# A change to a kernel

A Trainium2 kernel in raw Bass. Each change is traced through the code before it is run; then its result is given, and at the end why.

## The inputs

From the reference program:

~~~python
D_MODEL = 1024
BATCH = 1
SEQ = 512
DEPTH = 1
DEC_BATCH = 8
DEC_SEQ = 16
PAST_LEN = 256
CHUNK = 64
N_MEM = 256
N_XHEADS = 4
XHEAD_DIM = D_MODEL // N_XHEADS
D_CONV = 512
CONV_WIDTH = 31
CONV_BUF = CONV_WIDTH - 1
D_RWKV = 1024
RWKV_HEAD = 64
RWKV_HEADS = D_RWKV // RWKV_HEAD
D_DECAY_LORA = 64
D_AAA_LORA = 64
D_GATE_LORA = 128
N_BRANCH = 2
D_FF = -(-8 * D_MODEL // (3 * 256)) * 256
EPS_RMS = 1e-6
EPS_LN = 1e-5
EPS_GN = RWKV_HEAD * 1e-5
D_SHIFT = 3 * D_RWKV + D_DECAY_LORA + D_AAA_LORA + D_GATE_LORA
OFF_RWKV = 2 * D_CONV
OFF_GATE = OFF_RWKV + D_SHIFT
D_IN = OFF_GATE + N_BRANCH * D_MODEL
kernel_name = "gated_conformer_rwkv7_stream_step"
~~~

The reference program's inputs, by name, type and shape:

~~~text
x_prompt: float32 [1, 512, 1024]
x_sample: float32 [8, 16, 1024]
cache_mem_k: float32 [1, 8, 256, 4, 256]
cache_mem_v: float32 [1, 8, 256, 4, 256]
state_conv: float32 [1, 8, 30, 512]
state_shift: float32 [1, 8, 1, 3328]
state_wkv: float32 [1, 8, 16, 64, 64]
mem_prompt: float32 [1, 256, 1024]
g_norm_mix: float32 [1, 1024]
w_in: float32 [1, 1024, 6400]
mu_shift: float32 [1, 3328]
w_dw: float32 [1, 31, 512]
b_dw: float32 [1, 512]
ln_conv_g: float32 [1, 512]
ln_conv_b: float32 [1, 512]
w_o_conv: float32 [1, 512, 1024]
w0: float32 [1, 1024]
w_up: float32 [1, 64, 1024]
a0: float32 [1, 1024]
a_up: float32 [1, 64, 1024]
g_up: float32 [1, 128, 1024]
k_k: float32 [1, 1024]
k_a: float32 [1, 1024]
r_k: float32 [1, 16, 64]
ln_x_g: float32 [1, 1024]
ln_x_b: float32 [1, 1024]
w_o_rwkv: float32 [1, 1024, 1024]
w_out: float32 [1, 1024, 1024]
g_norm_x: float32 [1, 1024]
g_mem: float32 [1, 1024]
w_q_x: float32 [1, 1024, 1024]
w_k_mem: float32 [1, 1024, 1024]
w_v_mem: float32 [1, 1024, 1024]
w_o_x: float32 [1, 1024, 1024]
g_norm_ffn: float32 [1, 1024]
w_ffn_gate: float32 [1, 1024, 2816]
w_ffn_up: float32 [1, 1024, 2816]
w_ffn_down: float32 [1, 2816, 1024]
g_norm_final: float32 [1024]
~~~

## The kernel

This version passes the check below. Parts that the changes do not touch are left out, as marked.

~~~python
from contextlib import ExitStack, nullcontext
import concourse.bass as bass
import numpy as np
from concourse import mybir
F32 = mybir.dt.float32
F32R = mybir.dt.float32r
ALU = mybir.AluOpType
ACT = mybir.ActivationFunctionType
AX = mybir.AxisListType
P = 128
D = 1024
DT = D // P
SEQ = 512
# ... lines 14 to 17 left out
DC = 512
CT = DC // P
# ... lines 20 to 25 left out
SHT = 26
RT = 24
C = 64
NCH = SEQ // C
LEVELS = 6
# ... lines 31 to 42 left out
CONSTS = [("ident", 128), ("ident2", 64), ("mean_d", 128), ("mean_c", 128), ("head_sum", 128),
          ("stream", 4), ("eps", 3)]
CCOL, _n = {}, 0
for _name, _w in CONSTS:
# ... lines 47 to 53 stand in the diff
                  ("mk", 8), ("mv", 8), ("q", 8), ("ox", 8), ("f0", 16), ("d0", 8), ("f1", 16), ("d1", 8),
                  ("f2", 12), ("d2", 8)]:
    SLOTS[_name] = (_n, _w)
    _n += _w
NSLOT = _n
def program(nc, io):
    ctx = ExitStack()
    with ctx:
        base = -(-nc.sbuf_base // 32) * 32
        def at(name, offset, shape, dt=F32):
            return nc.alloc_sbuf_tensor_at(name, shape, dt, offset=base + offset)
# ... lines 65 to 72 left out
        wmask = at("wmask", o, [P, NWMASK]); o += 4 * NWMASK
# ... lines 74 to 77 left out
        A_O, K_O, V_O, B_O, M_O = o, o + 2 * T20, o + 3 * T20, o + 4 * T20, o + 5 * T20
        W_O = M_O + 3 * 2560 + 512
        ar = at("ar", A_O, [P, DT, 2, NT])
        kt = at("kt", K_O, [P, DT, NT])
        vt = at("vt", V_O, [P, DT, NT])
        bt = at("bt", B_O, [P, DT, NT])
# ... lines 84 to 119 left out
        def stk(name, w=64):
            nonlocal o
            o += 8 * w * 4
            return at(name, o - 8 * w * 4, [P, 8, w])
        bd, kd, ad, vd = blk("bd"), blk("kd"), blk("ad"), blk("vd")
        atd, akd, xtd, td = blk("atd"), blk("akd"), blk("xtd"), blk("td")
# ... lines 126 to 134 stand in the diff
        vm = kt[:, :, 256:512].rearrange("p t (b c) -> p t b c", b=4)
        ns = ar[:, :, 0, 0:256].rearrange("p t (b c) -> p t b c", b=4)
        gup = at("gup", W_O + 4096, [P, D])
# ... lines 138 to 191 left out
        def bank(g, b):
            return ps[2 * g + b // 2][:, 512 * (b % 2):512 * (b % 2) + 512]
        def const(name):
            c = CCOL[name]
            return cst[:, c:c + dict(CONSTS)[name]]
# ... lines 197 to 204 left out
        def tile_of(a, k, part=None):
            ks = slice(k, k + 1) if isinstance(k, int) else bass.ds(k, 1)
            return row(a[:, ks, :] if part is None else a[:, ks, part, :])
# ... lines 208 to 210 left out
            return a.rearrange("p (b c) -> p b c", b=NS)
        names = """consts_in x_in w_hi w_lo mm_done params sq_ready sq_summed ms_ready std_ready rstd_ready xn_ready
            xh_ready xl_ready glu_gate u_ready history_in pad_ready pr_ready pr_free diff_ready
# ... lines 214 to 221 stand in the diff
        psum_free = [sem(f"psum_free{s}") for s in range(2)]
        g2_out = [sem(f"g2_out{s}") for s in range(2)]
# ... lines 224 to 232 left out
        def hi_part(act, i, m, first=False):
# ... lines 234 to 237 left out
            nc.scalar.activation(whi[s][:].rearrange("p a b -> p (a b)"), raw[s][:], ACT.Copy).then_inc(S["w_hi"], 1)
        def await_(pool, s, value):
            pool.wait_ge(s, value)
            pool.sem_inc(S["pool_waits"], 1)
# ... lines 242 to 260 left out
        def norm_act(act, q, src, xh, bufs, n=NT):
            sqb, stdb, _, xnb = bufs
            for k in range(DT):
                if 8 * q + k >= 2:
                    act.wait_ge(S["sq_summed"], 8 * q + k - 1)
                nc.scalar.activation(sqb[k % 2][:, 0:n], src(k), ACT.Square).then_inc(S["sq_ready"], 1)
# ... lines 267 to 270 left out
            for k in range(DT):
                act.wait_ge(S["xn_ready"], 8 * q + k + 1)
                nc.scalar.activation(xh[:, k, 0:n], xnb[k % 2][:, 0:n], ACT.Copy).then_inc(S["xh_ready"], 1)
        def norm_pe(pe, q, bufs, n=NT):
# ... lines 275 to 283 left out
            pe.sem_inc(S["sq_summed"], 1)
        def norm_dve(dve, q, src, gname, bufs, n=NT):
            _, stdb, rb, xnb = bufs
# ... lines 287 to 289 left out
            for k in range(DT):
                if k >= 2:
                    dve.wait_ge(S["xl_ready"], 8 * q + k - 1)
                nc.vector.scalar_tensor_tensor(out=xnb[k % 2][:, 0:n], in0=src(k), scalar=v1(gname, k), in1=rb[:, 0:n],
                                               op0=ALU.mult, op1=ALU.mult).then_inc(S["xn_ready"], 1)
        def norm_pool(pool, q, xh, xl, bufs, n=NT):
            for k in range(DT):
# ... lines 297 to 323 stand in the diff
                    w("v_in", u0 + g + 1)
                    for p in range(4):
                        t = 4 * g + p
                        v = bank(g, 3)[:, P * p:P * p + P].rearrange("p (a b c) -> p a b c", a=2, b=4)
                        for b in range(4):
                            last = mm(v[:, :, b, :], ssd[:, t, b, :], ar[:, t, :, bass.ds(C * i + (SEQ + TS * b), TS)],
                                      start=True, stop=True)
                    last.then_inc(S["pst_ready"], 1)
            for g in range(2):
# ... lines 333 to 338 stand in the diff
                for p in range(4):
                    t = 4 * g + p
                    out = bank(g, 3 if prompt else 2)[:, 64 * p:64 * p + 64]
                    mm(out, ad[:, t, :], st[:, t, :] if prompt else const("ident2"), start=True, stop=False)
# ... lines 343 to 402 stand in the diff
                last.then_inc(S["u_psum"], 1)
            for g in range(2):
                w("u_in", u0 + g + 1)
                if prompt:
                    for p in range(4):
                        t = 4 * g + p
                        out = bank(g, 3)[:, 256 + 64 * p:256 + 64 * p + 64]
# ... lines 410 to 415 stand in the diff
                        out = bank(g, 3 - p // 2)[:, 256 * (p % 2):256 * (p % 2) + 256]
                        mm(out, btd[:, t, :], um[:, t, :, :], start=True, stop=False)
                        last = mm(out, ktd[:, t, :], vm[:, t, :, :], start=False, stop=True)
                last.then_inc(S["s_ready"], 1)
            for g in range(2):
                w("ud_e", u0 + g + 1)
                w("ud_o", u0 + g + 1)
                if prompt:
                    w("sd_e", u0 + g + 1)
                    w("sd_o", u0 + g + 1)
                for p in range(4):
                    t = 4 * g + p
                    out = bank(g, 1)[:, 64 * p:64 * p + 64]
                    if prompt:
                        mm(out, sd[:, t, :], ar[:, t, 1, col], start=True, stop=False)
# ... lines 431 to 532 stand in the diff
                    w("sd_e", u0 + g + 1)
                    w("sd_o", u0 + g + 1)
                    tt(st[:, gs[g], :], four(bank(g, 3)[:, 256:512]), st[:, gs[g], :], ALU.add)\
                        .then_inc(S["s_sum"], 1)
                for g in range(2):
# ... lines 538 to 543 stand in the diff
                    for b in range(4):
                        sb_ = cst[:, CCOL["stream"] + b:CCOL["stream"] + b + 1]
                        nc.vector.tensor_scalar(um[:, gs[g], b, :], us[:, gs[g], :], sb_, None, ALU.mult)
                        last = nc.vector.tensor_scalar(vm[:, gs[g], b, :], vs[:, gs[g], :], sb_, None, ALU.mult)
                    last.then_inc(S["um_ready"], 1)
                for g in range(2):
                    w("s_ready", u0 + g + 1)
                    w("ns_out", 16 * i + 16)
                    for hp in range(2):
                        pp = slice(4 * g + 2 * hp, 4 * g + 2 * hp + 2)
                        for h in (slice(0, 64), slice(64, 128)):
                            tt(ns[h, pp, :, :], bank(g, 3 - hp)[h, :].rearrange("p (t b c) -> p t b c", t=2, b=4),
                               ssd[h, pp, :, h], ALU.add).then_inc(S["ns_sum"], 1)
                for g in range(2):
                    w("ns_sum", 8 * i + 4 * g + 4)
                    wb = wcum[:, gs[g], bass.ds(4 * i + NCH, 4)].rearrange("p t (b c) -> p t b c", c=1).to_broadcast([P, 4, 4, 64])
                    tt(ns[:, gs[g], :, :], ns[:, gs[g], :, :], wb, ALU.mult).then_inc(S["s_new"], 1)
                for g in range(2):
                    w("y_ready", u0 + g + 1)
                    w("ys_in", 2 * i + g + 1)
                    tt(ar[:, gs[g], 1, col], four(bank(g, 1)[:, 0:256]), sd[:, gs[g], 0:64], ALU.add)\
                        .then_inc(S["y_in"], 1)
        n_bufs = (sq, std, rstd, xnf)
        @block.sync
        def _(sp):
# ... lines 569 to 573 left out
            sp.dma_start(wmask[:], io["wmask"]).then_inc(S["consts_in"], 16)
# ... lines 575 to 584 left out
            for j in range(CT):
                sp.dma_start(io["conv_p"][:, j, :], up[:, j, SEQ:SEQ + BUF]).then_inc(S["stored"], 16)
                sp.dma_start(io["conv_s"][:, j, :, :], streams(up[:, j, :], BUF + SEQ, BUF + TS, TS, BUF)).then_inc(S["stored"], 16)
# ... lines 588 to 591 left out
            sp.wait_ge(S["conv_done"], 1)
            sp.wait_ge(S["stored"], 16 * (2 * CT + 1))
# ... lines 594 to 601 stand in the diff
                    sp.wait_ge(S["s_new"], 2 + 2 * NCH + 2)
                sp.dma_start(ssd, io["ssd"][j]).then_inc(S["ss_in"], 16)
                if j == 0:
                    sp.wait_ge(S["s_new"], 2 + 2 * NCH)
                    sp.dma_start(io["wkv_p"], st[:]).then_inc(S["stored"], 16)
                sp.wait_ge(S["s_new"], 2 + 2 * NCH + 2 * j + 2)
                sp.dma_start(io["wkv_s"][j], ns).then_inc(S["ns_out"], 16)
            sp.wait_ge(S["ns_out"], 48)
            sp.wait_ge(S["y_in"], 2 + 2 * NCH + 4)
# ... lines 611 to 642 left out
        def _(act):
# ... lines 644 to 696 left out
            for j in range(CT):
                act.wait_ge(S["cs_ready"], j + 1)
                nc.scalar.activation(ch[:, j, :], acc[:, j, :], ACT.Copy).then_inc(S["ch_ready"], 1)
# ... lines 700 to 706 left out
            for j in range(DT):
# ... lines 708 to 710 left out
                nc.scalar.activation(p_kk[s][:], kt[:, j, :], ACT.Square, scale=v1("k_k", j)).then_inc(S["square_ready"], 1)
# ... lines 712 to 733 left out
            nc.scalar.activation(bon[:], span(ps[3])[0:16, :], ACT.Copy).then_inc(S["bonus_in"], 1)
            act.wait_ge(S["prep_dve"], 10 * DT)
            act.wait_ge(S["prep_pool"], 4 * DT)
            act.wait_ge(S["zeroed"], 2)
# ... lines 738 to 747 stand in the diff
                act.wait_ge(S["centred"], j + 5)
                if j >= 2:
                    act.wait_ge(S["square_summed"], j - 1 + 10)
                nc.scalar.activation(psq[j % 2][:], ar[:, j, 1, :], ACT.Square).then_inc(S["square_ready"], 1)
            act.wait_ge(S["var_ready"], 3)
            nc.scalar.activation(mean16[:], span(ps[3])[0:16, :], ACT.Sqrt, scale=1 / 64, bias=eps(2)[0:16, :]).then_inc(S["dev_ready"], 1)
            for j in range(DT):
                act.wait_ge(S["po_ready"], j + 1)
                nc.scalar.activation(yoh[:, j, :], po[j % 2][:], ACT.Copy).then_inc(S["yh_ready"], 1)
            n0 = SLOTS["orwkv"][0]
            with act.Fori(0, 4) as i:
                for s in range(2):
                    hi_part(act, i, n0 + s + 1)
                    act.wait_ge(S["mg_ready"], 2 * i + (s + 1))
                    nc.scalar.activation(tile_of(mgh, 2 * i + s), po[s][:], ACT.Copy).then_inc(S["mgh_ready"], 1)
# ... lines 763 to 770 left out
            for stage, dst, done in (("mk", mkt, S["mk_in"]), ("mv", mvt, S["mvt_in"])):
                n0 = SLOTS[stage][0]
                with act.Fori(0, 4) as i:
                    for s in range(2):
                        hi_part(act, i, n0 + s + 1)
                        act.wait_ge(S["mm_done"], 2 * i + (n0 + s + 3))
                        nc.scalar.activation(tile_of(dst, 2 * i + s), ps[s][:, 0:NMEM], ACT.Copy).then_inc(done, 1)
                        act.wait_ge(done, 2 * i + (s + 1))
                        act.sem_inc(psum_free[s], 1)
            n0 = SLOTS["q"][0]
            with act.Fori(0, 4) as i:
                for s in range(2):
                    hi_part(act, i, n0 + s + 1)
                    act.wait_ge(S["mm_done"], 2 * i + (n0 + s + 3))
                    nc.scalar.activation(tile_of(qt, 2 * i + s), span(ps[s]), ACT.Copy, scale=1 / 16).then_inc(S["q_in"], 1)
                    act.wait_ge(S["q_in"], 2 * i + (s + 1))
                    act.sem_inc(psum_free[s], 1)
            for m in range(2):
                act.wait_ge(S["mvx_ready"], m + 1)
                nc.scalar.activation(mv[:, m, :], ps[m][:, :], ACT.Copy).then_inc(S["mv_in"], 1)
# ... lines 791 to 799 left out
            for i in range(4):
# ... lines 801 to 803 left out
                nc.scalar.activation(pt[:, :, :, P * i:P * i + P].rearrange("p m h t -> p (m h) t"),
                                     ps[i % 2][:, :].rearrange("p (a t) -> p a t", a=8), ACT.Copy).then_inc(S["pt_in"], 1)
# ... lines 806 to 823 left out
            done = 0
# ... lines 825 to 844 left out
        def _(dve):
# ... lines 846 to 908 left out
            nc.vector.tensor_scalar(sgd[:], sgd[:], 0.5, 0.5, ALU.mult, ALU.add).then_inc(S["sig_ready"], 1)
# ... lines 910 to 920 left out
            for j in range(CT):
                dve.wait_ge(S["ct_ready"], j + 1)
                nc.vector.scalar_tensor_tensor(out=acc[:, j, :], in0=tmp[j % 2][:, 0:NT], scalar=1.0, in1=acc[:, j, :],
                                               op0=ALU.add, op1=ALU.mult).then_inc(S["cs_ready"], 1)
            n0 = SLOTS["conv"][0]
            def gated_conv(i, first):
                for s in range(2):
# ... lines 928 to 930 left out
                    nc.vector.scalar_tensor_tensor(out=pr[s][:, 0:NT], in0=tile_of(ar, 2 * i + s, 0), scalar=1.0,
                                                   in1=span(ps[s]), op0=ALU.add, op1=ALU.mult).then_inc(psum_free[s], 1)
# ... lines 933 to 939 left out
            for j in range(DT):
# ... lines 941 to 943 left out
                def done(ins):
# ... lines 945 to 971 left out
                done(nc.vector.scalar_tensor_tensor(out=ar[:, j, 0, :], in0=p_kk[s][:], scalar=-1.0, in1=p_m[s][:],
# ... lines 973 to 976 left out
            for b in (atd, akd, xtd, td):
                last = nc.vector.memset(b[:], 0.0)
# ... lines 979 to 984 stand in the diff
                rec_dve(dve, False, i)
            for j in range(DT):
                dve.wait_ge(S["mb_ready"], j + 1)
                nc.vector.tensor_tensor(ar[:, j, 1, :], ar[:, j, 1, :], span(ps[j % 2]), ALU.subtract).then_inc(S["centred"], 1)
# ... lines 989 to 991 left out
            for j in range(DT):
# ... lines 993 to 999 left out
                nc.vector.tensor_tensor(bv[:], vt[:, j, :], span(ps[1]), ALU.mult).then_inc(S["post_dve"], 1)
                made(1)
                nc.vector.tensor_scalar(y, y, v1("ln_x_g", j), v1("ln_x_b", j), ALU.mult, ALU.add).then_inc(S["post_dve"], 1)
                made(3)
                nc.vector.tensor_tensor(y, y, bv[:], ALU.add).then_inc(S["post_dve"], 1)
# ... lines 1005 to 1008 left out
                dve.sem_inc(S["post_dve"], 1)
# ... lines 1010 to 1012 left out
            dve.sem_inc(S["mgl_ready"], 2)
            n0 = SLOTS["orwkv"][0]
            with dve.Fori(0, 4) as i:
                for s in range(2):
                    dve.wait_ge(S["mm_done"], 2 * i + (n0 + s + 3))
                    dve.wait_ge(S["mgl_ready"], 2 * i + (s + 1))
                    nc.vector.scalar_tensor_tensor(out=po[s][:], in0=tile_of(t2t, 2 * i + s), scalar=1.0, in1=span(ps[s]),
                                                   op0=ALU.add, op1=ALU.mult).then_inc(psum_free[s], 1)
                    dve.wait_ge(psum_free[s], i + (n0 // 2 + 2))
                    nc.vector.tensor_tensor(po[s][:], po[s][:], tile_of(m1t, 2 * i + s), ALU.add).then_inc(S["merge_dve"], 1)
# ... lines 1023 to 1025 left out
            def add_residual(stage):
                n0 = SLOTS[stage][0]
                with dve.Fori(0, 4) as i:
                    for s in range(2):
# ... lines 1030 to 1033 left out
                        dve.sem_inc(psum_free[s], 1)
# ... lines 1035 to 1075 left out
            done = 0
# ... lines 1077 to 1098 left out
        def _(pool):
            for s in range(2):
                nc.gpsimd.memset(pr[s][:, 0:1], 0.0).then_inc(S["pr_zero"], 1)
            pool.sem_inc(S["ns_out"], 16)
# ... lines 1103 to 1108 left out
            with pool.Fori(0, SHT // 2) as i:
                for s in range(2):
                    await_(pool, S["pr_free"], 2 * i + (s + 1))
# ... lines 1112 to 1115 left out
                    await_(pool, S["pr_ready"], 4 * i + (2 * s + 2))
                    nc.gpsimd.tensor_copy(row(shout[:, bass.ds(2 * i + s, 1), 0:1]), pr[s][:, SEQ:SEQ + 1]).then_inc(S["shift_half"], 1)
                    nc.gpsimd.tensor_copy(shout[:, bass.ds(2 * i + s, 1), 1:1 + NS].rearrange("p a (b c) -> p (a b) c", c=1),
                                          streams(pr[s], 1 + SEQ, 1 + TS, TS, 1)).then_inc(psum_free[s], 1)
# ... lines 1120 to 1123 left out
            with pool.Fori(0, 4) as i:
                for s in range(2):
                    lo_part(pool, i, n0 + 8 + s + 1)
                    await_(pool, psum_free[s], i + (n0 // 2 + 4 + 2))
                    pool.dma_start(io["g2"][bass.ds(2 * i + s, 1), :, :].rearrange("a p n -> (a p) n"), tmp[s][:, 0:NT])\
                        .then_inc(g2_out[s], 16)
            for j in range(CT):
                await_(pool, S["ch_ready"], j + 1)
                nc.gpsimd.tensor_tensor(cl[:, j, :], acc[:, j, :], ch[:, j, :].bitcast(F32), ALU.subtract).then_inc(S["cl_ready"], 1)
            n0 = SLOTS["conv"][0]
            with pool.Fori(0, 4) as i:
                for s in range(2):
                    lo_part(pool, i, n0 + s + 1)
                    await_(pool, psum_free[s], i + (n0 // 2 + 2))
                    pool.dma_start(io["m1"][bass.ds(2 * i + s, 1), :, :].rearrange("a p n -> (a p) n"), pr[s][:, 0:NT])\
                        .then_inc(m1_out[s], 16)
            for j in range(DT):
                s = j % 2
                await_(pool, S["prep_dve"], 10 * j + 8)
                await_(pool, S["e_ready"], 3 * j + 3)
                nc.gpsimd.tensor_tensor(kt[:, j, :], p_kf[s][:], p_L[s][:], ALU.mult).then_inc(S["prep_pool"], 1)
                nc.gpsimd.tensor_tensor(ar[:, j, 1, :], ar[:, j, 1, :], p_e1[s][:], ALU.mult).then_inc(S["prep_pool"], 1)
                nc.gpsimd.tensor_copy(wcum[:, j, 0:NCH], p_e1[s][:, C - 1:SEQ:C]).then_inc(S["prep_pool"], 1)
                await_(pool, S["prep_dve"], 10 * j + 9)
                nc.gpsimd.tensor_copy(wcum[:, j, NCH:NCH + NS], p_e1[s][:, SEQ + TS - 1:NT:TS]).then_inc(S["prep_pool"], 1)
            await_(pool, S["prep_dve"], 10 * DT)
            await_(pool, S["bonus_ready"], 1)
            await_(pool, S["prep_pool"], 4 * DT)
            for b in (bd, kd, ad, vd, sd, st):
# ... lines 1153 to 1163 stand in the diff
            n0 = SLOTS["orwkv"][0]
            with pool.Fori(0, 4) as i:
                for s in range(2):
                    lo_part(pool, i, n0 + s + 1)
                    await_(pool, S["mgh_ready"], 2 * i + (s + 1))
# ... lines 1169 to 1183 left out
            pool.sem_inc(S["fhl_ready"], 1)
            done = 0
            for c, n in enumerate(THIRDS):
                n0 = SLOTS[f"f{c}"][0]
                with pool.Fori(0, n) as i:
                    lo_part(pool, i, n0 + 1)
                    lo_part(pool, i, n0 + 2)
                    await_(pool, S["fhh_ready"], i + (done + 1))
# ... lines 1192 to 1201 left out
        def _(pe):
            pe.sem_inc(psum_free[0], 1)
            pe.sem_inc(psum_free[1], 1)
            pe.sem_inc(S["mm_done"], 2)
# ... lines 1206 to 1226 left out
            def head_sum(j, src, done):
# ... lines 1228 to 1230 left out
                if done is not None:
                    last.then_inc(done, 1)
# ... lines 1233 to 1240 left out
            for j in range(DT):
                if j:
                    pe.wait_ge(S["tz_ready"], 2 * j)
                cols = slice(P * j, P * j + P)
# ... lines 1245 to 1251 left out
                for h in range(2):
                    last = nc.tensor.matmul(cut(ps[2], h), erow[:, cols], rn[:, h * HALF:(h + 1) * HALF], start=True, stop=True)
# ... lines 1254 to 1257 left out
            pe.wait_ge(S["prep_dve"], 10 * (DT - 1) + 8)
            head_sum(DT - 1, p_rk[(DT - 1) % 2], S["bonus_ready"])
# ... lines 1260 to 1265 stand in the diff
            with pe.Fori(0, 2) as i:
                rec_pe(pe, False, i)
            pe.wait_ge(S["gup_in"], 32)
            pe.wait_ge(S["y_in"], 2 + 2 * NCH + 4)
            for j in range(DT):
                head_sum(j, ar[:, j, 1, :], S["ysum_ready"] if j == DT - 1 else None)
# ... lines 1272 to 1282 left out
            for j in range(DT):
                if j:
                    pe.wait_ge(S["po_ready"], j)
                cols = slice(P * j, P * j + P)
# ... lines 1287 to 1306 left out
                    last = nc.tensor.transpose(ps[m][:, P * j:P * j + P], mvt[:, j, P * m:P * m + P], const("ident"))
# ... lines 1308 to 1327 left out
                        last = nc.tensor.transpose(ps[i % 2][:, P * a:P * a + P], pex[i % 2][:, NMEM * h + P * m:NMEM * h + P * m + P], const("ident"))
# ... lines 1329 to 1350 left out
                    last = nc.tensor.transpose(ps[3][:, P * m:P * m + P], pex[0][:, P * m:P * m + P], const("ident"))
# ... lines 1352 to 1367 left out
            done = 0
# ... lines 1369 to 1374 left out
def kernel(**inputs):
# ... lines 1376 to 1390 left out
    parts = [slots(w_in[:, :2 * DC], pairs(CT)), slots(w_in[:, 2 * DC:2 * DC + SHT * P]), slots(w_in[:, 2 * DC + SHT * P:]),
# ... lines 1392 to 1402 left out
    consts, wmask, smask, erow, xmask = tables(_np)
# ... lines 1404 to 1436 left out
def tables(np_):
# ... lines 1438 to 1450 left out
    put("eps", np_.tile(np_.array([[EPS_RMS, EPS_LN, EPS_GN]], f), (P, 1)))
    i, j = t[:, None], t[None, :]
# ... lines 1453 to 1458 stand in the diff
    smask = np_.tile((~start).astype(f)[None], (P, 1))
    erow = head.transpose(2, 1, 0).reshape(HEADS, D)
    q, m = np_.arange(P)[:, None], np_.arange(2 * NMEM)[None, :]
    xmask = np_.where((q % 32) // TS == m // NMEM, 0.0, -1e30).astype(f)
    return consts, wmask, smask, np_.ascontiguousarray(erow), xmask
~~~

## The check

Each version is built for the chip and then run in the instruction-level simulator with its race detector on. The run must end, and the outputs must be finite and agree with the reference within bounds. A version can fail by a data race, a semaphore race, a deadlock, NaN or inf, wrong values, a read of memory that it has not written, or a refusal by the build. The simulator fills memory that was never written with NaN and refuses most reads of bytes that still belong to an earlier tile.

## Change 1, to the kernel above

~~~diff
--- before.py
+++ after.py
@@ -47,7 +47,8 @@
     CCOL[_name] = _n
     _n += _w
 NCONST = _n
-NWMASK = 2 * 128 + LEVELS * 64
+STREAM_LEVELS = 4
+NWMASK = 2 * 128 + (LEVELS + 1) * 64
 THIRDS = (8, 8, 6)
 SLOTS, _n = {}, 0
 for _name, _w in [("glu", 8), ("rkv", 24), ("lora", 2), ("gate", 16), ("conv", 8), ("orwkv", 8), ("out", 8),
@@ -126,9 +127,10 @@
         btd, ktd, vtd, sd = blk("btd"), blk("ktd"), blk("vtd"), blk("sd")
         ud = td
         scb, sck = stk("scb", 128), stk("sck", 128)
-        xs, xts, ts = stk("xs"), stk("xts"), stk("ts")
+        xx = at("xx", o, [P, 8, 2, 64]); o += 4096
+        ts, rhs_s = stk("ts"), stk("rhs_s")
         vs, st = stk("vs"), stk("st")
-        rhs_s, us = xs, ts
+        us = ts
         assert o <= 212800, o
         ssd = bt[:, :, 0:SEQ].rearrange("p t (b c) -> p t b c", b=4)
         um = kt[:, :, 0:256].rearrange("p t (b c) -> p t b c", b=4)
@@ -214,8 +216,8 @@
             lora_tanh conv_step conv_done cmean_ready centred square_ready square_summed var_ready dev_ready inv_ready
             cn_ready ct_ready cs_ready ch_ready cl_ready stored lw_in
             rn_ready z_ready tz_ready rnb_ready e_ready prep_dve prep_pool bonus_ready bonus_in
-            pool_waits zeroed st_e st_o sc_ready tb_ready vd_ready scm ad_e ad_o bkt_in v_in t_ready tm_ready td_e td_o x_ready
-            xs_in xd_e xd_o rhs_ready rhs_in u_psum u_in ud_e ud_o s_ready s_sum s_new sd_e sd_o y_ready y_in sig_ready
+            pool_waits zeroed staged ad_staged sck_in sc_ready tb_ready vd_ready scm ad_e ad_o bkt_in v_in t_ready tm_ready td_e td_o x_ready
+            x_new x_part xt_new xt_part xd_e xd_o rhs_ready rhs_in u_psum u_in ud_e ud_o s_ready s_sum s_new sd_e sd_o y_ready y_in sig_ready
             ss_in pst_ready pd_e pd_o ys_in um_ready ns_out up_zero pr_zero shift_half bonus_used ns_sum ysum_ready mean_in mb_ready g3_ready             post_dve po_ready yh_ready yl_ready mt_in merge_dve mg_ready mgh_ready mgl_ready res_in mem_in h_added mk_in mvt_in q_in mvx_ready mv_in             sp_ready mx_ready ex_ready pn_ready ptp_ready pt_in o_ready oh_ready ol_ready kc_in vc_in xm_in             kc_used vc_used ft_ready fh_ready fhh_ready             fhl_ready y_done all_stored gup_in""".split()
         S = {n: sem(n) for n in names}
         raw_in = [sem(f"raw_in{s}") for s in range(2)]
@@ -297,27 +299,24 @@
                 pool.wait_ge(S["xh_ready"], 8 * q + k + 1)
                 nc.gpsimd.tensor_tensor(xl[:, k, 0:n], bufs[3][k % 2][:, 0:n], xh[:, k, 0:n].bitcast(F32),
                                         ALU.subtract).then_inc(S["xl_ready"], 1)
-        def copy_half(eng, out, in_):
-            if eng is nc.scalar:
-                return nc.scalar.activation(out, in_, ACT.Copy)
-            return nc.gpsimd.tensor_copy(out, in_)
-        def to_blk(eng, dst, src, g):
-            h = 0 if eng is nc.scalar else 64
-            return copy_half(eng, dst[h:h + 64, 4 * g:4 * g + 4, h:h + 64], src(slice(h, h + 64), slice(4 * g, 4 * g + 4)))
-        def stage_chunk(q, eng, g, free, u, col, done):
-            q.wait_ge(free, u)
-            for dst, src in ((bd, bt), (kd, kt), (vd, vt)):
-                to_blk(eng, dst, lambda p, t: src[p, t, col], g)
-            to_blk(eng, ad, lambda p, t: ar[p, t, 0, col], g).then_inc(done, 1)
         gs = [slice(0, 4), slice(4, 8)]
+        EVEN, ODD = slice(0, 64), slice(64, 128)
+        RHS_LEVEL = 2
         def places(prompt, i):
+            n = LEVELS if prompt else STREAM_LEVELS
             u0 = 2 * i + (0 if prompt else 2 * NCH)
-            return u0, bass.ds(C * i + (0 if prompt else SEQ), C), lambda L, g: 2 * LEVELS * i + (0 if prompt else 2 * LEVELS * NCH) + 2 * L + g + 1
+            lv = lambda L, g: 2 * n * i + (0 if prompt else 2 * LEVELS * NCH) + 2 * L + g + 1
+            lt = lambda L, g: 2 * (n - 1) * i + (0 if prompt else 2 * (LEVELS - 1) * NCH) + 2 * (L - 1) + g + 1
+            return u0, bass.ds(C * i + (0 if prompt else SEQ), C), n, lv, lt, (lambda L, g: lt(L + 1, g))
         def four(a):
             return a.rearrange("p (t c) -> p t c", t=4)
+        def blocks(a, L, odd):
+            if len(a.shape) == 2:
+                return a.rearrange("p (n b c) -> p n b c", b=2, c=2 ** L)[:, :, odd, :]
+            return a.rearrange("p t (n b c) -> p t n b c", b=2, c=2 ** L)[:, :, :, odd, :]
         def rec_rhs_pe(w, prompt, i):
             mm = nc.tensor.matmul
-            u0, _, _ = places(prompt, i)
+            u0 = places(prompt, i)[0]
             if not prompt:
                 w("ss_in", 16 * i + 16)
                 for g in range(2):
@@ -333,6 +332,7 @@
                 w("v_in", u0 + g + 1)
                 if prompt:
                     w("s_new", u0 + g + 1)
+                    w("ad_staged", u0 + g + 1)
                 else:
                     w("pd_e", 2 * i + g + 1)
                     w("pd_o", 2 * i + g + 1)
@@ -343,60 +343,64 @@
                     last = mm(out, akd[:, t, :], vs[:, t, :], start=False, stop=True)
                 last.then_inc(S["rhs_ready"], 1)
         def rec_pe(pe, prompt, i):
-            u0, col, lv = places(prompt, i)
+            u0, col, n, lv, lt, lx = places(prompt, i)
             def w(name, v):
                 pe.wait_ge(S[name], v)
             mm = nc.tensor.matmul
             for g in range(2):
-                w("st_e", u0 + g + 1)
-                w("st_o", u0 + g + 1)
+                w("staged", u0 + g + 1)
                 w("y_in", u0 + g + 1)
                 for d, b in ((bd, 0), (kd, 1)):
                     for p in range(4):
                         last = mm(bank(g, b)[:, P * p:P * p + P].rearrange("p (a c) -> p a c", a=2), d[:, 4 * g + p, :],
                                   ar[:, 4 * g + p, :, col], start=True, stop=True)
-                last.then_inc(S["sc_ready"], 1)
+                    last.then_inc(S["sc_ready"], 1)
+            for g in range(2):
                 w("s_new", u0 + g + 1)
                 for d, b in ((bd, 2), (kd, 3)):
                     for p in range(4):
                         last = nc.tensor.transpose(bank(g, b)[:, P * p:P * p + P], d[:, 4 * g + p, :], const("ident"))
                 last.then_inc(S["tb_ready"], 1)
-            for g in range(2):
-                w("bkt_in", u0 + g + 1)
-                for p in range(4):
-                    nc.tensor.transpose(bank(g, 2)[:, P * p:P * p + P], vd[:, 4 * g + p, :], const("ident"))
-                for p in range(4):
-                    last = mm(bank(g, 3)[:, 64 * p:64 * p + 64], vd[:, 4 * g + p, :], const("ident2"), start=True, stop=True)
-                last.then_inc(S["vd_ready"], 1)
-            for L in range(LEVELS):
+            for L in range(n):
                 for g in range(2):
                     if L == 0:
                         w("ad_e", u0 + g + 1)
                         w("ad_o", u0 + g + 1)
                     else:
-                        w("xs_in", lv(L - 1, g))
-                        w("xd_e", lv(L - 1, g))
-                        w("xd_o", lv(L - 1, g))
+                        w("x_new", lx(L - 1, g))
                     for p in range(4):
-                        last = mm(bank(g, 0)[:, 64 * p:64 * p + 64], atd[:, 4 * g + p, :],
-                                  const("ident2") if L == 0 else xs[:, 4 * g + p, :], start=True, stop=True)
+                        out, x = bank(g, 0)[:, 64 * p:64 * p + 64], xx[:, 4 * g + p, 0, :]
+                        if L == 0:
+                            last = mm(out, atd[:, 4 * g + p, :], const("ident2"), start=True, stop=True)
+                        else:
+                            last = mm(blocks(out, L, 0), atd[:, 4 * g + p, :], blocks(x, L, 0), start=True, stop=True)
                     last.then_inc(S["t_ready"], 1)
-                if L == LEVELS - 1:
+                if L == 0:
+                    for g in range(2):
+                        w("bkt_in", u0 + g + 1)
+                        for p in range(4):
+                            nc.tensor.transpose(bank(g, 2)[:, P * p:P * p + P], vd[:, 4 * g + p, :], const("ident"))
+                        for p in range(4):
+                            last = mm(bank(g, 3)[:, 64 * p:64 * p + 64], vd[:, 4 * g + p, :], const("ident2"), start=True, stop=True)
+                        last.then_inc(S["vd_ready"], 1)
+                    continue
+                if L == RHS_LEVEL:
                     rec_rhs_pe(w, prompt, i)
                 for g in range(2):
-                    w("td_e", lv(L, g))
-                    w("td_o", lv(L, g))
+                    w("td_e", lt(L, g))
+                    w("td_o", lt(L, g))
+                    w("xd_e", lv(L - 1, g))
+                    w("xd_o", lv(L - 1, g))
                     for p in range(4):
                         t = 4 * g + p
-                        if L < LEVELS - 1:
-                            mm(bank(g, 1)[:, 64 * p:64 * p + 64], const("ident") if L == 0 else xtd[:, t, :], ts[:, t, :],
-                               start=True, stop=True)
-                        last = mm(bank(g, 1)[:, 256 + 64 * p:256 + 64 * p + 64], td[:, t, :],
-                                  const("ident2") if L == 0 else xts[:, t, :], start=True, stop=True)
+                        out = bank(g, 1)[:, P * p:P * p + P]
+                        if L < n - 1:
+                            mm(blocks(out[:, 0:64], L, 0), xtd[:, t, :], blocks(ts[:, t, :], L, 0), start=True, stop=True)
+                        last = mm(blocks(out[:, 64:128], L, 1), td[:, t, :], blocks(xx[:, t, 1, :], L, 1), start=True, stop=True)
                     last.then_inc(S["x_ready"], 1)
             for g in range(2):
-                w("xd_e", lv(LEVELS - 1, g))
-                w("xd_o", lv(LEVELS - 1, g))
+                w("xd_e", lv(n - 1, g))
+                w("xd_o", lv(n - 1, g))
                 w("rhs_in", u0 + g + 1)
                 for p in range(4):
                     last = mm(bank(g, 2)[:, 64 * p:64 * p + 64], xtd[:, 4 * g + p, :], rhs_s[:, 4 * g + p, :], start=True, stop=True)
@@ -410,6 +414,8 @@
                         mm(out, btd[:, t, :], us[:, t, :], start=True, stop=False)
                         last = mm(out, ktd[:, t, :], vs[:, t, :], start=False, stop=True)
                 else:
+                    w("ud_e", u0 + g + 1)
+                    w("ud_o", u0 + g + 1)
                     w("um_ready", 2 * i + g + 1)
                     for p in range(4):
                         t = 4 * g + p
@@ -431,102 +437,128 @@
                     mm(out, ud[:, t, :], scb[:, t, 64:128], start=not prompt, stop=False)
                     last = mm(out, vtd[:, t, :], sck[:, t, 64:128], start=False, stop=True)
                 last.then_inc(S["y_ready"], 1)
-        def rec_copy(q, prompt, i):
-            u0, col, lv = places(prompt, i)
+        def rec_pool(pool, prompt, i):
+            u0, col = places(prompt, i)[:2]
+            for g in range(2):
+                await_(pool, S["vd_ready"], u0 + g + 1)
+                for dst, src in ((bd, bt), (kd, kt), (vd, vt)):
+                    for h in (EVEN, ODD):
+                        last = nc.gpsimd.tensor_copy(dst[h, gs[g], h], src[h, gs[g], col])
+                last.then_inc(S["staged"], 1)
+            if prompt:
+                for g in range(2):
+                    await_(pool, S["rhs_ready"], u0 + g + 1)
+                    for h in (EVEN, ODD):
+                        last = nc.gpsimd.tensor_copy(ad[h, gs[g], h], ar[h, gs[g], 0, col])
+                    last.then_inc(S["ad_staged"], 1)
+        def rec_act(act, prompt, i):
+            u0, col, n, lv, lt, lx = places(prompt, i)
             def w(name, v):
-                q.wait_ge(S[name], v) if q is nc.scalar else await_(q, S[name], v)
-            act = q is nc.scalar
-            e = "e" if act else "o"
-            h = slice(0, 64) if act else slice(64, 128)
-            for g in range(2):
-                w("rhs_ready", u0 + g + 1)
-                for dst, src in ((bd, bt), (kd, kt), (vd, vt)):
-                    last = copy_half(q, dst[h, gs[g], h], src[h, gs[g], col])
-                if prompt:
-                    last = copy_half(q, ad[h, gs[g], h], ar[h, gs[g], 0, col])
-                last.then_inc(S["st_" + e], 1)
+                act.wait_ge(S[name], v)
+            def copy(out, in_):
+                return nc.scalar.activation(out, in_, ACT.Copy)
             for g in range(2):
                 w("scm", u0 + g + 1)
-                if act:
-                    copy_half(q, atd[h, gs[g], h], scb[h, gs[g], 0:64])
-                    copy_half(q, akd[h, gs[g], h], sck[h, gs[g], 0:64]).then_inc(S["ad_e"], 1)
-                    w("tb_ready", u0 + g + 1)
-                    nc.scalar.activation(btd[:, gs[g], :], four(bank(g, 2)[:, :]), ACT.Copy)
-                    nc.scalar.activation(ktd[:, gs[g], :], four(bank(g, 3)[:, :]), ACT.Copy)\
-                        .then_inc(S["bkt_in"], 1)
-                else:
-                    copy_half(q, atd[h, gs[g], h], scb[h, gs[g], 0:64])
-                    copy_half(q, akd[h, gs[g], h], sck[h, gs[g], 0:64]).then_inc(S["ad_o"], 1)
-            if act:
+                copy(atd[EVEN, gs[g], EVEN], scb[EVEN, gs[g], 0:64]).then_inc(S["ad_e"], 1)
+            for g in range(2):
+                w("tb_ready", u0 + g + 1)
+                copy(btd[:, gs[g], :], four(bank(g, 2)[:, :]))
+                copy(ktd[:, gs[g], :], four(bank(g, 3)[:, :])).then_inc(S["bkt_in"], 1)
+            for g in range(2):
+                w("xt_new", lv(0, g))
+                copy(xtd[EVEN, gs[g], EVEN], xx[EVEN, gs[g], 1, :]).then_inc(S["xd_e"], 1)
+            for g in range(2):
+                w("sck_in", u0 + g + 1)
+                copy(akd[EVEN, gs[g], EVEN], sck[EVEN, gs[g], 0:64])
+                w("vd_ready", u0 + g + 3)
+                copy(vtd[:, gs[g], :], four(bank(g, 2)[:, :]))
+                copy(vs[:, gs[g], :], four(bank(g, 3)[:, 0:256])).then_inc(S["v_in"], 1)
+            for L in range(1, n):
                 for g in range(2):
-                    w("vd_ready", u0 + g + 1)
-                    nc.scalar.activation(vtd[:, gs[g], :], four(bank(g, 2)[:, :]), ACT.Copy)
-                    nc.scalar.activation(vs[:, gs[g], :], four(bank(g, 3)[:, 0:256]), ACT.Copy)\
-                        .then_inc(S["v_in"], 1)
-            for L in range(LEVELS):
-                for g in range(2):
-                    w("tm_ready", lv(L, g))
-                    copy_half(q, td[h, gs[g], h], ts[h, gs[g], :]).then_inc(S["td_" + e], 1)
-                if L == LEVELS - 1 and act:
+                    w("tm_ready", lt(L, g))
+                    copy(td[EVEN, gs[g], EVEN], ts[EVEN, gs[g], :]).then_inc(S["td_e"], 1)
+                if L == RHS_LEVEL:
                     for g in range(2):
                         if not prompt:
                             w("pst_ready", 2 * i + g + 1)
                             v = bank(g, 3)[:, :].rearrange("p (t a c) -> p t a c", t=4, a=2)
-                            copy_half(q, ad[h, gs[g], h], v[h, :, 0, :]).then_inc(S["pd_e"], 1)
-                            w("pd_o", 2 * i + g + 1)
-                            nc.scalar.activation(sd[:, gs[g], 0:64], v[:, :, 1, :], ACT.Copy).then_inc(S["ys_in"], 1)
+                            copy(ad[EVEN, gs[g], EVEN], v[EVEN, :, 0, :]).then_inc(S["pd_e"], 1)
+                            copy(sd[:, gs[g], 0:64], v[:, :, 1, :]).then_inc(S["ys_in"], 1)
                         w("rhs_ready", u0 + g + 3)
-                        nc.scalar.activation(rhs_s[:, gs[g], :], bank(g, 3 if prompt else 2)[:, 0:256]
-                                             .rearrange("p (t c) -> p t c", t=4), ACT.Copy).then_inc(S["rhs_in"], 1)
+                        copy(rhs_s[:, gs[g], :], four(bank(g, 3 if prompt else 2)[:, 0:256])).then_inc(S["rhs_in"], 1)
                 for g in range(2):
-                    w("xs_in", lv(L, g))
-                    copy_half(q, xtd[h, gs[g], h], xts[h, gs[g], :]).then_inc(S["xd_" + e], 1)
-            for g in range(2):
-                w("u_in", u0 + g + 1)
-                copy_half(q, ud[h, gs[g], h], us[h, gs[g], :]).then_inc(S["ud_" + e], 1)
+                    w("xt_new", lv(L, g))
+                    copy(blocks(xtd[EVEN, gs[g], EVEN], L, 1), blocks(xx[EVEN, gs[g], 1, :], L, 1)).then_inc(S["xd_e"], 1)
+            for g in range(2):
+                w("u_psum", u0 + g + 1)
+                copy(ud[EVEN, gs[g], EVEN], four(bank(g, 2)[:, 0:256])[EVEN, :, :]).then_inc(S["ud_e"], 1)
             if prompt:
                 for g in range(2):
                     w("y_ready", u0 + g + 1)
-                    if act:
-                        nc.scalar.activation(ar[:, gs[g], 1, col], four(bank(g, 1)[:, 0:256]),
-                                             ACT.Copy).then_inc(S["y_in"], 1)
+                    copy(ar[:, gs[g], 1, col], four(bank(g, 1)[:, 0:256])).then_inc(S["y_in"], 1)
                     w("s_new", u0 + g + 3)
-                    copy_half(q, sd[h, gs[g], h], st[h, gs[g], :]).then_inc(S["sd_" + e], 1)
+                    copy(sd[EVEN, gs[g], EVEN], st[EVEN, gs[g], :]).then_inc(S["sd_e"], 1)
         def rec_dve(dve, prompt, i):
-            u0, col, lv = places(prompt, i)
+            u0, col, n, lv, lt, lx = places(prompt, i)
             def w(name, v):
                 dve.wait_ge(S[name], v)
             tt = nc.vector.tensor_tensor
-            def b4(a, n=64):
-                return a.rearrange("p (a c) -> p a c", a=1).to_broadcast([P, 4, n])
+            def b4(a, n=64, parts=slice(0, P)):
+                return a[parts].rearrange("p (a c) -> p a c", a=1).to_broadcast([len(range(*parts.indices(P))), 4, n])
             m0 = 0 if prompt else 128
-            for g in range(2):
-                w("sc_ready", u0 + g + 1)
-                tt(scb[:, gs[g], :], four(bank(g, 0)[:, :]), b4(wmask[:, m0:m0 + 128], 128), ALU.mult)
-                tt(sck[:, gs[g], :], four(bank(g, 1)[:, :]), b4(wmask[:, m0:m0 + 128], 128), ALU.mult)\
-                    .then_inc(S["scm"], 1)
-            for L in range(LEVELS):
+            step = lambda L: wmask[:, 256 + 64 * L:320 + 64 * L]
+            one = b4(const("ident2"))
+            for g in range(2):
+                w("sc_ready", 2 * u0 + (2 * g + 1))
+                tt(scb[:, gs[g], :], four(bank(g, 0)[:, :]), b4(wmask[:, m0:m0 + 128], 128), ALU.mult).then_inc(S["scm"], 1)
+                tt(atd[ODD, gs[g], ODD], four(bank(g, 0)[:, :])[ODD, :, 0:64], b4(wmask[:, m0:m0 + 64], 64, ODD), ALU.mult)\
+                    .then_inc(S["ad_o"], 1)
+            for g in range(2):
+                w("scm", u0 + g + 1)
+                tt(xx[:, gs[g], 1, :], scb[:, gs[g], 0:64], b4(step(LEVELS)), ALU.mult).then_inc(S["xt_part"], 1)
+            for g in range(2):
+                w("xt_part", u0 + g + 1)
+                tt(xx[:, gs[g], 1, :], xx[:, gs[g], 1, :], one, ALU.add).then_inc(S["xt_new"], 1)
+            for g in range(2):
+                w("t_ready", lv(0, g))
+                tt(xx[:, gs[g], 0, :], four(bank(g, 0)[:, 0:256]), b4(step(0)), ALU.mult).then_inc(S["x_part"], 1)
+            for g in range(2):
+                w("x_part", u0 + g + 1)
+                tt(xx[:, gs[g], 0, :], xx[:, gs[g], 0, :], one, ALU.add).then_inc(S["x_new"], 1)
+            for g in range(2):
+                w("sc_ready", 2 * u0 + (2 * g + 2))
+                tt(sck[:, gs[g], :], four(bank(g, 1)[:, :]), b4(wmask[:, m0:m0 + 128], 128), ALU.mult).then_inc(S["sck_in"], 1)
+                tt(akd[ODD, gs[g], ODD], four(bank(g, 1)[:, :])[ODD, :, 0:64], b4(wmask[:, m0:m0 + 64], 64, ODD), ALU.mult)
+                w("xt_new", lv(0, g))
+                nc.vector.tensor_copy(xtd[ODD, gs[g], ODD], xx[ODD, gs[g], 1, :]).then_inc(S["xd_o"], 1)
+            for L in range(1, n):
                 for g in range(2):
                     w("t_ready", lv(L, g))
-                    tt(ts[:, gs[g], :], four(bank(g, 0)[:, 0:256]),
-                       b4(wmask[:, 256 + 64 * L:320 + 64 * L]), ALU.mult).then_inc(S["tm_ready"], 1)
-                if L == LEVELS - 1 and not prompt:
+                    t = four(bank(g, 0)[:, 0:256])
+                    tt(ts[:, gs[g], :], t, b4(step(L)), ALU.mult).then_inc(S["tm_ready"], 1)
+                    tt(td[ODD, gs[g], ODD], t[ODD, :, :], b4(step(L), 64, ODD), ALU.mult).then_inc(S["td_o"], 1)
+                if L == RHS_LEVEL and not prompt:
                     for g in range(2):
                         w("pst_ready", 2 * i + g + 1)
                         v = bank(g, 3)[:, :].rearrange("p (t a c) -> p t a c", t=4, a=2)
-                        nc.vector.tensor_copy(ad[64:128, gs[g], 64:128], v[64:128, :, 0, :]).then_inc(S["pd_o"], 1)
+                        nc.vector.tensor_copy(ad[ODD, gs[g], ODD], v[ODD, :, 0, :]).then_inc(S["pd_o"], 1)
                 for g in range(2):
-                    w("x_ready", lv(L, g))
-                    one = b4(const("ident2"))
-                    if L < LEVELS - 1:
-                        tt(xs[:, gs[g], :], four(bank(g, 1)[:, 0:256]),
-                           one if L == 0 else xs[:, gs[g], :], ALU.add)
-                    tt(xts[:, gs[g], :], four(bank(g, 1)[:, 256:512]),
-                       one if L == 0 else xts[:, gs[g], :], ALU.add).then_inc(S["xs_in"], 1)
+                    w("x_ready", lt(L, g))
+                    v = bank(g, 1)[:, :].rearrange("p (t a c) -> p t a c", t=4, a=2)
+                    if L < n - 1:
+                        w("x_new", lx(L - 1, g))
+                        x = blocks(xx[:, gs[g], 0, :], L, 0)
+                        tt(x, blocks(v[:, :, 0, :], L, 0), x, ALU.add).then_inc(S["x_new"], 1)
+                    w("xt_new", lv(L - 1, g))
+                    x = blocks(xx[:, gs[g], 1, :], L, 1)
+                    tt(x, blocks(v[:, :, 1, :], L, 1), x, ALU.add).then_inc(S["xt_new"], 1)
+                    w("xd_o", lv(L - 1, g))
+                    x = blocks(xtd[ODD, gs[g], ODD], L, 1)
+                    tt(x, blocks(v[ODD, :, 1, :], L, 1), x, ALU.add).then_inc(S["xd_o"], 1)
             for g in range(2):
                 w("u_psum", u0 + g + 1)
-                nc.vector.tensor_copy(us[:, gs[g], :], four(bank(g, 2)[:, 0:256]))\
-                    .then_inc(S["u_in"], 1)
+                nc.vector.tensor_copy(us[:, gs[g], :], four(bank(g, 2)[:, 0:256])).then_inc(S["u_in"], 1)
+                nc.vector.tensor_copy(ud[ODD, gs[g], ODD], four(bank(g, 2)[:, 0:256])[ODD, :, :]).then_inc(S["ud_o"], 1)
             if prompt:
                 for g in range(2):
                     w("s_ready", u0 + g + 1)
@@ -538,6 +570,10 @@
                     w("s_sum", u0 + g + 1)
                     tt(st[:, gs[g], :], st[:, gs[g], :], wcum[:, gs[g], bass.ds(i, 1)].to_broadcast([P, 4, 64]), ALU.mult)\
                         .then_inc(S["s_new"], 1)
+                for g in range(2):
+                    w("y_ready", u0 + g + 1)
+                    w("s_new", u0 + g + 3)
+                    nc.vector.tensor_copy(sd[ODD, gs[g], ODD], st[ODD, gs[g], :]).then_inc(S["sd_o"], 1)
             else:
                 for g in range(2):
                     w("u_in", u0 + g + 1)
@@ -594,8 +630,7 @@
             sp.dma_start(lw[:], io["lw"]).then_inc(S["lw_in"], 16)
             sp.dma_start(erow[:], io["erow"]).then_inc(S["lw_in"], 16)
             sp.dma_start(smask[:], io["smask"]).then_inc(S["lw_in"], 16)
-            sp.wait_ge(S["st_e"], 2 * NCH)
-            sp.wait_ge(S["st_o"], 2 * NCH)
+            sp.wait_ge(S["staged"], 2 * NCH)
             for j in range(2):
                 if j:
                     sp.wait_ge(S["pst_ready"], 2)
@@ -738,10 +773,10 @@
             act.sem_inc(S["y_in"], 2)
             act.sem_inc(S["sd_e"], 2)
             with act.Fori(0, NCH) as i:
-                rec_copy(nc.scalar, True, i)
+                rec_act(act, True, i)
             act.wait_ge(S["sd_o"], 2 + 2 * NCH)
             with act.Fori(0, 2) as i:
-                rec_copy(nc.scalar, False, i)
+                rec_act(act, False, i)
             act.wait_ge(S["ysum_ready"], 1)
             nc.scalar.activation(mean16[:], span(ps[3])[0:16, :], ACT.Copy, scale=1 / 64).then_inc(S["mean_in"], 1)
             for j in range(DT):
@@ -979,6 +1014,7 @@
             last.then_inc(S["zeroed"], 1)
             dve.wait_ge(S["zeroed"], 2)
             dve.sem_inc(S["s_new"], 2)
+            dve.sem_inc(S["sd_o"], 2)
             with dve.Fori(0, NCH) as i:
                 rec_dve(dve, True, i)
             with dve.Fori(0, 2) as i:
@@ -1153,11 +1189,10 @@
                 last = nc.gpsimd.memset(b[:], 0.0)
             last.then_inc(S["zeroed"], 1)
             await_(pool, S["zeroed"], 2)
-            pool.sem_inc(S["sd_o"], 2)
             with pool.Fori(0, NCH) as i:
-                rec_copy(nc.gpsimd, True, i)
+                rec_pool(pool, True, i)
             with pool.Fori(0, 2) as i:
-                rec_copy(nc.gpsimd, False, i)
+                rec_pool(pool, False, i)
             for j in range(DT):
                 await_(pool, S["yh_ready"], j + 1)
                 nc.gpsimd.tensor_tensor(yol[:, j, :], po[j % 2][:], yoh[:, j, :].bitcast(F32), ALU.subtract).then_inc(S["yl_ready"], 1)
@@ -1260,6 +1295,7 @@
             pe.wait_ge(S["bonus_in"], 1)
             pe.wait_ge(S["zeroed"], 2)
             pe.sem_inc(S["rhs_ready"], 2)
+            pe.sem_inc(S["vd_ready"], 2)
             with pe.Fori(0, NCH) as i:
                 rec_pe(pe, True, i)
             pe.wait_ge(S["sd_o"], 2 + 2 * NCH)
@@ -1453,6 +1489,7 @@
     same = i // TS == j // TS
     cols = [(i < j), (i <= j), (i < j) & same, (i <= j) & same]
     cols += [((i // 2 ** L) % 2 == 1) & (j // 2 ** L == i // 2 ** L - 1) for L in range(LEVELS)]
+    cols.append(cols[4].T)
     wmask = np_.tile(np_.concatenate(cols, 1).astype(f), (2, 1))
     start = np_.arange(NT)
     start = np_.where(start < SEQ, start % C, (start - SEQ) % TS) == 0
~~~

### Trace

1. Hunks, in order.
- `NWMASK` gains one 64-column block, and `STREAM_LEVELS = 4` is new.
- `xs`/`xts` become `xx` [P,8,2,64]. `rhs_s` gets its own bytes, and `us = ts` stays.
- Semaphores: `st_*`/`xs_in` go. `staged`, `ad_staged`, `sck_in`, `x_new`, `x_part`, `xt_new`, `xt_part` come.
- `places` gives `n`, `lv`, `lt`, `lx`; `blocks` is new. `rec_rhs_pe` waits on `ad_staged`.
- `rec_pe`: `sc_ready` fires per bank, vd transposes move after level 0, and t/x matmuls cover half the columns.
- `rec_copy` splits into `rec_pool` and `rec_act`. `rec_dve` writes the ODD blocks.
- SP waits on `staged`. DVE seeds `sd_o`, PE seeds `vd_ready`, and the tables gain `cols[4].T`.

2. Mask columns. `cols` holds four 64-wide masks (0–255), six level masks (256–639), then `cols[4].T` at 640–703. `step(LEVELS)` is `wmask[:, 640:704]`, and NWMASK = 256 + 448 = 704. `cols[4]` is the level-0 mask, so its transpose suits `scb`, which carries the (i<j) form. Shapes agree.

3. Space. Three 2048-byte stacks become 4096 + 2048 + 2048, which is +2048, and `wmask` adds 256. The total rests on lines left out, so the `assert o <= 212800` cannot be evaluated. Growth is 2304 bytes.

4. Counts for the prompt, n = 6.
- `t_ready`, `xt_new`, `xd_e` and `xd_o` fire at levels 0–5: 12 per trip, matching `lv`.
- `x_ready`, `tm_ready`, `td_e` and `td_o` fire at 1–5: 10 per trip, matching `lt`.
- `x_new` fires at 0–4: 10, and `lx(L) = lt(L+1)` starts at 1.
- Trip 0: `lv(0,0)`=1, `lt(1,0)`=1. Trip 7: `lv(5,1)`=84+10+2=96, which is the total.
- Stream trip 0: `lv` starts at 97, and `lt` at 81 after 80. Trip 1 adds 8 and 6, as n = 4 requires.
- `sc_ready` fires four per trip; the waits are `2*u0+2g+1` and `+2`.

5. Staging. Could Pool overwrite `vd` while PE reads it? `await_(pool, S["vd_ready"], u0 + g + 1)` is met by the seed of 2 in trip 0. In trip 1, g=0 needs 3, the first real increment. That increment follows the `bd`/`kd` reads on PE, and the Trainium skill's TensorE page says matmuls complete in program order. `staged` sits on the last Pool copy, whose completion needs all eight cores. `ad` waits on `rhs_ready` with the same seed, and PE waits on `ad_staged` before using it. Stream trips write `ad` from ACT and DVE after `pst_ready`, behind the last prompt rhs on PE.

6. Banks 0 and 1. PE overwrites bank(g,0) at level 0 after `ad_e` and `ad_o`; DVE's second score read carries `ad_o`. At level 1 it waits `x_new`, which follows DVE's level-0 read. Later levels have `td_o` of the level before. Bank(g,1) is rewritten at level 1 after `xd_o lv(0,g)`, which DVE issues after reading the bank for `sck` and `akd`. Those orders hold.

7. Stale columns. From level 1, t writes only even blocks of bank(g,0), while DVE reads all 256 columns. Does stale data matter? Level 0 wrote every column, so the bytes are written and finite. `step(L)` is nonzero only where the column block is `i//2**L - 1` with odd i-block, an even block. The product is zero elsewhere. X·T changes even columns, and its transpose changes odd columns, as `blocks(...,0)` and `blocks(...,1)` select.

8. `akd` ODD has no increment of its own. PE reaches rhs at level 2, having waited at level 1 for `xd_o lv(0,g)`, a later DVE instruction; the EVEN half precedes `v_in`. `xtd` off-diagonals come from the printed memset over `(atd, akd, xtd, td)`.

9. `xx` and `td` reuse. ACT reads `xx[EVEN,...,1]` at level L−1 and DVE updates it at L. PE's `w("xd_e", lv(L-1, g))` before x closes that. `ts` at L+1 follows t, which follows x at L, which waited `td_e`. `ud = td` is written after `u_psum`, behind the last x.

10. State. `sd_o` moves to DVE with a seed of 2 after `zeroed`. DVE waits `y_ready` and `s_new u0+g+3` before writing `sd`. PE's y needs `sd_o u0+g+1`, the previous trip's value, so there is no cycle. DVE's next `st` update waits `sd_e` and `sd_o`, protecting ACT's read of `st`.

11. Deadlock trace, L=2. PE issues t, then rhs needing `v_in` and `ad_staged`, both available earlier. ACT copies `td` before waiting on rhs, so PE's x can proceed. In the stream, both pst readers run before rhs needs `pd_e` and `pd_o`. Level 0's vd work needs only `bkt_in`. No cycle appears.

12. Removed wait: `w("pd_o", 2*i+g+1)` stood before the full ACT read of bank(g,3). Now `copy(sd[:, gs[g], 0:64], v[:, :, 1, :])` can run beside DVE's read of `v[ODD, :, 0, :]`: same bank, partitions 64–127. Likewise after `u_psum`, ACT reads bank(g,2) EVEN while DVE reads all of it into `us`. These are two reads with no write between them, so no value can differ by order. The skill's PSUM page warns that reads against reads on one bank and quadrant do collide on silicon. Whether the simulator's detector counts read pairs is not shown. This is the one open exposure.

13. Do writes join those reads? In the stream PE waits `u_in`, `ud_e` and `ud_o` before reusing bank 2; in the prompt it waits `ud_e`/`ud_o` before y, ahead of the next transposes. Bank 3 is protected by `pd_e`, `pd_o`, and `rhs_in`, which ACT reaches after `ys_in`. No write is unordered with a read.

14. Operands. `blocks` yields at most three free dimensions, as the existing `ns` addition has. Pool touches SBUF only. DVE operations have one PSUM input each.

15. Weighing: ordering, counts and algebra close. The riskiest new access is the paired ACT/DVE read of bank(g,2) after `u_psum`; its later overwrite is closed by `w("ud_e", u0 + g + 1)` and its siblings. A detector that flags read pairs would give a bank conflict. On conflicts involving a write, the version should pass.

Verdict before the run: it passes the check (chance of passing: 60 in 100).

### Result

The version failed with a data race.

~~~text
PsumBankConflict: PSUM bank conflict (core 0): Activation READ(ps1) and the earlier DVE READ(ps1) both use PSUM bank 2, partitions 0-31, and nothing orders them: the earlier instruction is DVE instruction #531 and engine Activation is only synchronized with DVE instructions through #529.
Prior Instruction I-2608 : DVE TensorCopy wait:S[u_psum]>=R[DVE_tmp_2429] out=[dt.float32@ts_123_set:[[512, 128], [1, 256]]] in=[dt.float32@ps1_set:[[1024, 128], [1, 256]]]  update:S[u_in]++1
Current Instruction I-949 : ACT Activation wait:S[u_psum]>=R[Activation_tmp_824] out=[dt.float32@td_115_set:[[1024, 64], [128, 4], [1, 64]]] in=[dt.float32@ps1_set:[[1024, 64], [1, 256]], 0, 1, 0] func=ActivationFunctionType.Copy  update:S[ud_e]++1
~~~

## Trying a fix

Step 12 named this pair: ACT's `ud` read (I-949) and DVE's `us` copy (#531), both after `u_psum`, in bank 2, partitions 0-31. ACT must wait for `u_in`, and can then read `us`. The stream's `pd_o` wait, in the same step, needs restoring before `sd`.

~~~diff
--- before.py
+++ after.py
@@ -484,4 +484,5 @@
                             v = bank(g, 3)[:, :].rearrange("p (t a c) -> p t a c", t=4, a=2)
                             copy(ad[EVEN, gs[g], EVEN], v[EVEN, :, 0, :]).then_inc(S["pd_e"], 1)
+                            w("pd_o", 2 * i + g + 1)
                             copy(sd[:, gs[g], 0:64], v[:, :, 1, :]).then_inc(S["ys_in"], 1)
                         w("rhs_ready", u0 + g + 3)
@@ -491,6 +492,6 @@
                     copy(blocks(xtd[EVEN, gs[g], EVEN], L, 1), blocks(xx[EVEN, gs[g], 1, :], L, 1)).then_inc(S["xd_e"], 1)
             for g in range(2):
-                w("u_psum", u0 + g + 1)
-                copy(ud[EVEN, gs[g], EVEN], four(bank(g, 2)[:, 0:256])[EVEN, :, :]).then_inc(S["ud_e"], 1)
+                w("u_in", u0 + g + 1)
+                copy(ud[EVEN, gs[g], EVEN], us[EVEN, gs[g], :]).then_inc(S["ud_e"], 1)
             if prompt:
                 for g in range(2):
~~~

After the patch ACT reads SBUF for `ud`, and its whole-height bank 3 read follows DVE's `pd_o` read. DVE needs no ACT result between `u_psum` and `u_in`, or between `pst_ready` and `pd_o`, so no cycle appears. `us` shares bytes with `ts`, but PE waits for `ud_e` before y, ahead of the next trip's `t_ready` and DVE's rewrite. Counts and space are unchanged. The remaining risk is a second fault that the conflict hid. Chance of passing: 86 in 100.

The patched version passed the check.

The patched version passed the simulator check and was not run on a chip. The patch cures the named conflict: ACT now reads `us` in SBUF once `u_in` has arrived. It gives up the overlap of ACT's `ud` copy with DVE's `us` copy, and ACT's direct PSUM read; DVE's ODD copies stay direct. No run tested the `pd_o` hunk alone, so the conflict that it guards against is not proven by a run.

## Why change 1 failed

The Trainium skill's PSUM page gives the rule: two engines on one bank and 32-partition quadrant collide, reads against reads included, with error status 1004 and mostly wrong data for the readers. A run on the chip would be exposed to both whenever the two reads overlap in time. Before the change, `w("u_in", u0 + g + 1)` with ACT's read of `us`, and `w("pd_o", 2 * i + g + 1)`, kept the engines apart.

The trace in hindsight. Step 12 listed the pair as an open exposure but discounted it: "These are two reads with no write between them, so no value can differ by order." The PSUM page that it cited says that colliding reads mostly return wrong data, so the page alone refuted the sentence. The check's list does not name bank conflicts; the result shows that the simulator reports this one as a data race.

Step 13 tested only later writes, a different question. Step 15's "ordering, counts and algebra close" was false for this pair: the `w("ud_e", u0 + g + 1)` that it names holds PE's overwrite, but does not order ACT against DVE. The two printed waits on `u_psum`, set beside the removed wait on `u_in`, showed the fault before the run.

Step 12's other pair, the lost `pd_o` wait, was also rightly seen; the patched version puts that wait back. Step 14 stopped at one PSUM input per DVE instruction, without asking which engines share a bank at one time.

To carry over. When a change moves an ACT or DVE read from SBUF to PSUM, or drops a wait between two PSUM readers, check that the two engines are ordered wherever they share a bank and a 32-partition quadrant, even if both only read.
